# A change to a kernel

A Trainium2 kernel in raw Bass. Each change is traced through the code before it is run; then its result is given, and at the end why.

## The inputs

From the reference program:

~~~python
D_MODEL = 1024
BATCH = 1
SEQ = 256
DEPTH = 2
HEAD_DIM = 64
RMS_EPS = 1e-6
ROPE_THETA = 10000.0
Q_BLOCK = 128
N_BRANCHES = 3
BRANCH_WIDTH = 512
SSM_WIDTH = BRANCH_WIDTH
SSM_GROUP = 16
SSM_GROUPS = SSM_WIDTH // SSM_GROUP
SSM_STATE = 64
DT_MIN = 0.001
DT_MAX = 0.1
NSA_HEADS = 8
NSA_KV_HEADS = 2
NSA_GROUP = NSA_HEADS // NSA_KV_HEADS
NSA_WIDTH = NSA_HEADS * HEAD_DIM
NSA_KV_COLS = 3 * 2 * NSA_KV_HEADS * HEAD_DIM
NSA_GATE_COLS = 3 * NSA_HEADS
CMP_LEN = 32
CMP_STRIDE = 16
CMP_HIDDEN = 128
SEL_LEN = 64
SEL_TOPK = 16
WINDOW = 512
FORCE_BONUS = 1e6
SB_HEADS = 8
SB_WIDTH = SB_HEADS * HEAD_DIM
D_FF = 2816
CONV_WIDTH = 3
IN_WIDTH = SSM_WIDTH + NSA_WIDTH + NSA_KV_COLS + NSA_GATE_COLS + 3 * SB_WIDTH + N_BRANCHES * D_MODEL
kernel_name = "hybrid_s5_nsa_stickbreak_gated_merge"
~~~

The reference program's inputs, by name, type and shape:

~~~text
x: float32 [1, 256, 1024]
norm_mix: float32 [2, 1024]
w_in: float32 [2, 1024, 6424]
ssm_lam_re: float32 [2, 32, 64]
ssm_lam_im: float32 [2, 32, 64]
ssm_log_step: float32 [2, 32]
ssm_b_re: float32 [2, 32, 64, 16]
ssm_b_im: float32 [2, 32, 64, 16]
ssm_c_re: float32 [2, 32, 16, 64]
ssm_c_im: float32 [2, 32, 16, 64]
ssm_d: float32 [2, 32, 16]
ssm_w_glu: float32 [2, 512, 512]
cmp_w1_k: float32 [2, 32, 64, 128]
cmp_w2_k: float32 [2, 128, 64]
cmp_pos_k: float32 [2, 32, 64]
cmp_w1_v: float32 [2, 32, 64, 128]
cmp_w2_v: float32 [2, 128, 64]
cmp_pos_v: float32 [2, 32, 64]
w_branch: float32 [2, 3, 512, 1024]
w_out: float32 [2, 1024, 1024]
norm_ffn: float32 [2, 1024]
ffn_w_up: float32 [2, 1024, 5632]
ffn_conv_w: float32 [2, 3, 5632]
ffn_conv_b: float32 [2, 5632]
ffn_w_down: float32 [2, 2816, 1024]
norm_final: float32 [1024]
~~~

## The kernel

This version passes the check below. Parts that the changes do not touch are left out, as marked.

~~~python
from contextlib import ExitStack
import concourse.bass as bass
from concourse import mybir
F32 = mybir.dt.float32
F32R = mybir.dt.float32r
ALU = mybir.AluOpType
ACT = mybir.ActivationFunctionType
AX = mybir.AxisListType.X
P = 128
D = 1024
T = 256
DEPTH = 2
KD = D // P
NT = T // P
# ... lines 15 to 124 left out
def constants():
# ... lines 126 to 137 left out
    for t in range(NT):
# ... lines 139 to 149 left out
class Tally:
    def __init__(self, sem, name, per_round, start=0, rounds=DEPTH):
        self.sem, self.name, self.per_round, self.start, self.made = sem, name, per_round, start, 0
        self.total = per_round * rounds
    def up(self, n=1):
        self.made += n
        return n
    def last(self):
        return self.start + self.made
    def at(self, r, k):
        return r * self.per_round + (self.start + k)
def build(nc, x, norm_mix, w_in, ssm_lam_re, ssm_lam_im, ssm_log_step, ssm_b_re, ssm_b_im,
# ... lines 162 to 164 left out
    with ExitStack() as ctx:
# ... lines 166 to 170 left out
        def sem(name, per_round=0, start=0, rounds=DEPTH):
# ... lines 172 to 176 left out
        xr = sb("xr", [P, NT, D])
# ... lines 178 to 183 left out
        mr = sb("mr", [P, NT, D])
        rstd = sb("rstd", [P, NT])
        ssum = sb("ssum", [P, NT, 2])
        sbias = sb("sbias", [P, NT])
# ... lines 188 to 198 left out
        vn = sb("vn", [P, NT, 2, P])
        ng = sb("ng", [P, NT, 3 * HEADS])
# ... lines 201 to 207 left out
        ginv = sb("ginv", [P, NT, 3 * HEADS])
# ... lines 209 to 214 left out
        sbv = sb("sbv", [P, NT, CH])
# ... lines 216 to 218 left out
        s5p = sb("s5p", [P, 18, DEPTH * ST])
# ... lines 220 to 262 left out
        gates = gate[:, :, :].rearrange("p a b -> p (a b)").rearrange("p (n t d) -> p n t d", n=3, t=NT)
        xn = gates[:, 2]
        g_next, g_ffn = gates[:, 1, 0], gates[:, 1, 1]
        glu_w = tab[:, 0].rearrange("p t c -> p (t c)").rearrange("p (k n) -> p k n", k=JC)
        def cmp_w(r):
            return (mr, xn)[r].rearrange("p a b -> p (a b)").rearrange("p (a e) -> p a e", e=P)
# ... lines 269 to 283 left out
        x_in = [sem(f"x_in{i}") for i in range(NT)]
        g_in = [sem(f"g_in{i}", 16) for i in range(2)]
        setup = sem("setup")
        passed = sem("passed")
        out_sent = sem("out_sent")
# ... lines 289 to 308 left out
        x_ready = sem("x_ready", 4, -4, 2 * DEPTH)
        sq_done = sem("sq_done", 4, 0, 2 * DEPTH + 1)
        bias_ready = sem("bias_ready", 2, 0, 2 * DEPTH + 1)
        last_scale = sem("last_scale", 0)
        last_gain = sem("last_gain", 0)
        last_rows = sem("last_rows", 0)
        root_ready = sem("root_ready", 2, 0, 2 * DEPTH + 1)
        xn_ready = sem("xn_ready", 4, 0, 2 * DEPTH + 1)
        xn_ready.total -= 1
# ... lines 318 to 339 left out
        dve_step = sem("dve_step")
# ... lines 341 to 394 left out
        down_done = sem("down_done", 4)
# ... lines 396 to 439 left out
        od = out.rearrange("b (t p) d -> p (b t) d", p=P)
        def half(h):
            return slice(CH * h, CH * h + CH)
        last_g = gates[:, 0, 1, half(1)]
        def order(n, t, h):
            return 1 + (2 * h + t if n % 2 else 2 * t + h)
# ... lines 446 to 451 left out
        def of_layers(ap):
            return ap.rearrange("p (l r) -> p l r", l=DEPTH)
# ... lines 454 to 456 left out
        square, cs2, sn2 = th, kk, red
# ... lines 458 to 465 left out
        def _(sp):
            sp.dma_start(xr[:, 0, :], xd[:, 0, :]).then_inc(x_in[0].sem, 16)
            sp.dma_start(kon[:, K_ID:K_ID + P], consts[:, K_ID:K_ID + P]).then_inc(ident_in.sem, 16)
            sp.dma_start(xr[:, 1, :], xd[:, 1, :]).then_inc(x_in[1].sem, 16)
            sp.wait_ge(setup.sem, 1)
            sp.sem_inc(passed.sem, 1)
            sp.dma_start(stP[L_RE:L_RE + DEPTH * ST, :], ssm_lam_re.rearrange("l (t w) p -> (l t) (w p)", w=2))\
                .then_inc(lam_in.sem, 16)
            sp.dma_start(stP[L_IM:L_IM + DEPTH * ST, :], ssm_lam_im.rearrange("l (t w) p -> (l t) (w p)", w=2))\
                .then_inc(lam_in.sem, 16)
            for l in range(DEPTH):
# ... lines 477 to 486 left out
            def load(l, i):
# ... lines 488 to 491 left out
                sp.sem_inc(passed.sem, 1)
# ... lines 493 to 513 left out
                else:
                    b, h = at
                    dst = dst.rearrange("p (k n) -> p k n", k=JC)
                    w = row(w_branch, l)[:, b, :, half(h)]
# ... lines 518 to 530 left out
            def load_ffn(l, i, part, c, turn=0, times=1):
# ... lines 532 to 534 left out
                sp.sem_inc(passed.sem, 1)
# ... lines 536 to 545 left out
            def load_rows(l):
                sp.wait_ge(params_free.sem, params_free.at(l, 0))
                sp.sem_inc(passed.sem, 1)
                par_in(stA[A_D:A_D + 4, :], row(ssm_d, l).rearrange("l (k g) i -> (l k) (g i)", k=4))
                for pos, own, st, swap in ((cmp_pos_k, A_PK, stA, A_PKS), (cmp_pos_v, A_PV, stB, B_PVS)):
                    src = row(pos, l).rearrange("l (a b) d -> (l a) b d", b=2)
                    par_in(stA[own:own + L2, :].rearrange("a (b d) -> a b d", b=2), src)
                    dst = st[swap:swap + L2, :].rearrange("a (b d) -> a b d", b=2)
                    for b in range(2):
                        par_in(dst[:, b:b + 1, :], src[:, 1 - b:2 - b, :])
                cw = row(ffn_conv_w, l)
                par_in(stB[B_W0:B_W0 + 2 * FT, :], cw[:, 0, :].rearrange("l (k p) -> (l k) p", p=P))
                par_in(stB[B_W1:B_W1 + 2 * FT, :], cw[:, 1, :].rearrange("l (k p) -> (l k) p", p=P))
                par_in(stC[C_W2:C_W2 + 2 * FT, :], cw[:, 2, :].rearrange("l (k p) -> (l k) p", p=P))
                par_in(stC[C_B:C_B + 2 * FT, :], row(ffn_conv_b, l).rearrange("l (k p) -> (l k) p", p=P))
            def load_mats(l):
                for r, w in enumerate((ssm_b_re, ssm_b_im)):
                    mat_in(bnat[:, r], row(w, l).rearrange("l (t w) p i -> (w p) (l t) i", w=2))
                for r, w in enumerate((ssm_c_re, ssm_c_im)):
                    mat_in(cnat[:, r], row(w, l).rearrange("l (j q) i p -> (q i) (l j) p", j=JC))
                for r, w in enumerate((cmp_w2_k, cmp_w2_v)):
                    mat_in(w2[:, r], row(w, l).rearrange("l e d -> (l e) d"))
            def load_pairs():
                for q in range(4):
                    for n in range(2):
                        r = HD * (q % 2) + 32 * n
                        sp.dma_start(in_pairs[r:r + 32, q // 2::2, :],
                                     uT[32 * q:32 * q + 32, :, HT * (1 - n):HT * (1 - n) + HT])\
                            .then_inc(pairs_in.sem, pairs_in.up(16))
            for l in range(DEPTH):
                load(l, 0)
                load(l, 1)
                load(l, 2)
                if l == 0:
# ... lines 580 to 594 stand in the diff
                        for n in (U_U, U_U + 1):
                            sp.wait_ge(unit_out[n % 2].sem, unit_out[n % 2].at(l, n // 2 + 1))
                        sp.wait_ge(par_turned.sem, par_turned.at(l, 3))
                        sp.sem_inc(passed.sem, 1)
                        load_pairs()
                    if i == 10:
                        sp.wait_ge(h_turned.sem, h_turned.at(l, 4))
                        sp.sem_inc(passed.sem, 1)
                        load_cmp(l, 1)
                    if i == I_Y + 4:
                        u = U_GLU - 1
                        sp.wait_ge(unit_out[u % 2].sem, unit_out[u % 2].at(l, u // 2 + 1))
                        sp.sem_inc(passed.sem, 1)
                        sp.dma_start(g_ffn, row(norm_ffn, l).broadcast_to([P, D]))\
                            .then_inc(g_in[0].sem, g_in[0].up(16))
                        after = norm_mix[l + 1:l + 2, :] if l < DEPTH - 1 else norm_final.rearrange("(o d) -> o d", o=1)
                        sp.dma_start(g_next, after.broadcast_to([P, D])).then_inc(g_in[1].sem, g_in[1].up(16))
                    if i == I_Y + 2:
                        sp.wait_ge(h5_ready.sem, h5_ready.at(l, ST // 2))
                        sp.sem_inc(passed.sem, 1)
                        sp.dma_start(glu_w, row(ssm_w_glu, l).rearrange("l (k p) n -> p (l k) n", p=P))\
                            .then_inc(glu_in.sem, glu_in.up(16))
                i = C_FFN
                load_ffn(l, i, "gate", 0)
                load_ffn(l, i + 1, "value", 0)
                load_ffn(l, i + 2, "gate", 1)
                load_ffn(l, i + 3, "value", 1)
                load_ffn(l, i + 4, "down", 0)
                if l + 1 < DEPTH:
                    load_rows(l + 1)
                    load_mats(l + 1)
                i += 5
                with sp.Fori(0, LOOP) as j:
                    for e in range(2):
                        for n, part in enumerate(("gate", "value", "down")):
                            c = j * 2 + (1 + e if part == "down" else 2 + e)
                            load_ffn(l, i + 3 * e + n, part, c, j, LOOP)
                i += 6 * LOOP
                load_ffn(l, i, "gate", STEPS - 1)
                load_ffn(l, i + 1, "value", STEPS - 1)
# ... lines 635 to 648 stand in the diff
            def mm(o, a, b, start, stop):
                return nc.tensor.matmul(o, a, b, start=start, stop=stop, skip_group_check=True)
            def tiles(n, lhs, rhs, kt, halves=(0, 1)):
                for m in halves:
                    for k in range(kt):
                        ins = mm(pj[n % 2][:, T * m:T * m + T], lhs(m, k), rhs(k), k == 0, k == kt - 1)
                if 1 in halves:
                    ins.then_inc(unit_done.sem, unit_done.up())
            def piece(l, s, o, turn=0):
                pe.wait_ge(w_lo.sem, w_lo.at(l, s + 1) + turn)
                hi, lo = (w[:, s % SPLIT, :].rearrange("p (k n) -> p k n", k=KD) for w in (wh, wl))
                for k in range(KD):
                    mm(o, hi[:, k, :], hh[:, k, :], k == 0, False)
                    mm(o, hi[:, k, :], hl[:, k, :], False, False)
                    ins = mm(o, lo[:, k, :], hh[:, k, :], False, k == KD - 1)
                return ins
            def across(l, s, t, o, first, n, start, stop):
                hi, lo = (w[:, s % SPLIT, 0:2 * n].rearrange("p (k n) -> p k n", k=2) for w in (wh, wl))
# ... lines 667 to 672 left out
            def wide(l, s, r, n, first, at=None):
                pe.wait_ge(w_lo.sem, w_lo.at(l, s + 1))
                for t in range(NT):
# ... lines 676 to 698 left out
            def turn_normed(n, t):
                for h in range(2):
                    pe.wait_ge(xn_ready.sem, xn_ready.at(n, 2 * t + h + 1))
                    turn(xn, t, h)
# ... lines 703 to 736 left out
            for h in range(2):
                mm(first_gain[h], ones_row, g_next[0:1, half(h)], True, True).then_inc(g_spread.sem, 1)
            pe.wait_ge(ident_in.sem, 16)
            for l in range(DEPTH):
# ... lines 741 to 749 left out
                for t in range(NT):
# ... lines 751 to 829 left out
                def cmp_out(r):
                    pe.wait_ge(hid_ready.sem, hid_ready.at(l, r + 1))
                    for s in range(2):
# ... lines 833 to 835 left out
                        else:
                            for t in range(NT):
# ... lines 838 to 841 left out
                def cmp_scores():
                    pe.wait_ge(kc_ready.sem, kc_ready.at(l, 1))
                    for i in range(4):
                        for t in range(NT):
                            c = 16 * (NT * i + t)
# ... lines 847 to 1000 left out
                pe.sem_inc(params_free.sem, 1)
                pe.wait_ge(b_split.sem, b_split.at(l, 5))
                for h in range(2):
                    for e in range(2):
                        for t in range(NT):
# ... lines 1006 to 1008 left out
                for h in range(2):
                    for r in range(4 - 2 * h):
                        first = 2 * r + JC if r < 2 else 2 * r - JC
                        wide(l, S_OUT + 4 * h + r, r, U_OUT + 2 * h, first,
                             [5 + 2 * (r // 2) + t for t in range(NT)] if h == 0 else None)
                        if h == 0 and r < 2:
                            turn_merged(l, r, 1)
                for t in range(NT):
# ... lines 1017 to 1044 left out
                def up(s, n, turn=0, times=1):
                    pe.wait_ge(unit_out[n % 2].sem, unit_out[n % 2].at(l, n // 2) + turn * 2)
                    for m in range(2):
                        pe.wait_ge(w_lo.sem, w_lo.at(l, s + m + 1) + turn * TURN)
                        hi, lo = (w[:, (s + m) % SPLIT, :].rearrange("p (k n) -> p k n", k=KD) for w in (wh, wl))
                        o = pjs[n % 2][:, m, :].rearrange("p (c t) -> p c t", c=2)
                        if s == S_FFN and m == 0:
                            first_rows(1, 0)
                            first_rows(1, 1)
                        for k in range(KD if s > S_FFN else 0):
                            mm(o, hi[:, k, :], h2[:, :, k, :], k == 0, False)
                        for k in range(KD):
                            ins = mm(o[:, 0, :], lo[:, k, :], hh[:, k, :], False, k == KD - 1)
                        ins.then_inc(w_used.sem, 1)
                        w_used.made += times
                def down(s, k, t, h, start, stop):
                    o, c = across_banks[2 * t + h][:, :], slice(T * k + P * t, T * k + P * t + P)
                    hi, lo = (w[:, (s + k) % SPLIT, half(h)] for w in (wh, wl))
# ... lines 1063 to 1065 left out
                def dn(s, c, turn=0, times=1):
                    pe.wait_ge(a_split.sem, a_split.at(l, c + 1) + turn * 2)
                    for k in range(2):
                        pe.wait_ge(w_lo.sem, w_lo.at(l, s + k + 1) + turn * TURN)
                        for t in range(NT):
# ... lines 1071 to 1088 left out
                if l + 1 < DEPTH:
# ... lines 1090 to 1095 left out
                for t in range(NT):
# ... lines 1097 to 1106 left out
                pe.sem_inc(w_used.sem, w_used.up())
        @block.scalar
        def _(a):
            A = nc.scalar.activation
            a.dma_start(g_next[0:1, :], norm_mix[0:1, :]).then_inc(g_row.sem, 16)
            def square(n, t, h):
                if n:
                    a.wait_ge(x_ready.sem, x_ready.at(n, order(n, t, h)))
                else:
                    a.wait_ge(x_in[t].sem, 16)
                A(xn[:, t, half(h)], xr[:, t, half(h)], ACT.Square, accum_out=ssum[:, t, h:h + 1])\
                    .then_inc(sq_done.sem, sq_done.up())
            def root(n, t):
                a.wait_ge(bias_ready.sem, bias_ready.at(n, t + 1))
                a.wait_ge(sq_done.sem, sq_done.at(n, order(n, t, 1)))
                A(rstd[:, t:t + 1], ssum[:, t, 1:2], ACT.Sqrt, bias=sbias[:, t:t + 1], scale=1.0 / D)\
                    .then_inc(root_ready.sem, root_ready.up())
            def turned_hi(l, n, t, h, k):
                a.wait_ge(h_turned.sem, h_turned.at(l, n))
                A(turned(hh, t, k), turned_bank(t, h), ACT.Copy).then_inc(h_hi.sem, h_hi.up())
            def load_root():
                A(one[:, 0:1], one[:, 1:2], ACT.Sqrt)
            def copy_out(l, n, dst, func=ACT.Copy, scale=1.0, src=None):
# ... lines 1130 to 1133 left out
                A(dst, src, func, scale=scale).then_inc(unit_out[n % 2].sem, unit_out[n % 2].up())
# ... lines 1135 to 1141 left out
            def split_hi(l, s, turn=0, times=1):
                i = PIECES[s][0]
                a.wait_ge(landed[i % RING].sem, chunk_at(l, i) + turn * 32)
                if kind_of(i) == "branch" and i < I_Y + 2:
                    a.wait_ge(upper_in[i - I_Y].sem, upper_in[i - I_Y].at(l, 16))
                if i < len(SIDES):
                    a.wait_ge(pair_in[i].sem, pair_in[i].at(l, 16 * SIDES[i]))
                a.wait_ge(w_used.sem, w_used.at(l, s + 1 - SPLIT) + turn * TURN)
                src, dst = piece_from(s, wh)
                A(dst, src, ACT.Copy).then_inc(w_hi.sem, 1)
                w_hi.made += times
            def spread_c():
                a.wait_ge(mats_in.sem, mats_in.at(0, 16 * 6))
                a.wait_ge(consts_in.sem, 16)
                for c, mask in enumerate((K_PAR, K_NPAR)):
                    for w in range(2):
                        ins = A(cx[:, c, :, STATES * w:STATES * w + STATES], cnat[:, c], ACT.Copy,
                                scale=kon[:, mask + w:mask + w + 1])
                    ins.then_inc(cx_ready.sem, cx_ready.up())
            def operands_out(l, step, banks):
                for h in range(2):
# ... lines 1163 to 1165 left out
                    A(dst, banks[h].rearrange("p (j q) -> p j q", j=JC), ACT.Copy).then_inc(bc_ready.sem, bc_ready.up())
            a.wait_ge(setup.sem, 5)
            for l in range(DEPTH):
                load_root()
                n = 2 * l
                if l:
                    split_hi(l, 0)
                    operands_out(l, 0, (bO, bY))
                square(n, 0, 0)
                square(n, 0, 1)
                root(n, 0)
                if l:
                    split_hi(l, 1)
                    split_hi(l, 2)
                    turned_hi(l, 1, 0, 0, 0)
                    turned_hi(l, 2, 0, 1, JC)
                square(n, 1, 0)
                square(n, 1, 1)
                if l:
                    operands_out(l, 1, (bO, bY))
                root(n, 1)
# ... lines 1187 to 1198 stand in the diff
                        .then_inc(step_exp.sem, 1)
                    a.wait_ge(ang_ready.sem, 1)
                    A(mag, lrs, ACT.Exp).then_inc(mag_ready.sem, 1)
                split_hi(l, 3)
                split_hi(l, 4)
                if l:
                    operands_out(l, 2, (bO, bY))
                if l == 0:
                    a.wait_ge(ang_ready.sem, 2)
                    A(sn, red, ACT.Sin)
                    A(sh, red, ACT.Sin, scale=0.5).then_inc(sin_ready.sem, 1)
                for t in range(NT):
                    w, k = summed(U_VG + t)
                    a.wait_ge(w.sem, w.at(l, k))
                    A(vn[:, t, :, :].rearrange("p b c -> p (b c)"), pj[t][:, 0:2 * P], ACT.Copy)
                    A(ng[:, t, :], pj[t][:, 2 * P:VG], ACT.Copy).then_inc(unit_out[t].sem, unit_out[t].up())
                    split_hi(l, 5 + t)
                for t in range(NT):
                    a.wait_ge(unit_out[t].sem, unit_out[t].at(l, 1))
                A(ng[:, :, :], ng[:, :, :], ACT.Tanh, scale=0.5).then_inc(ng_ready.sem, ng_ready.up())
                for n, dst in enumerate((kr[:, 0:2, :], kr[:, 2:4, :], qr[:, 0:2, :], qr[:, 2:4, :],
                                         uT[:, 0:2, :], uT[:, 2:4, :]), U_K):
                    split_hi(l, 2 * n + 3)
# ... lines 1222 to 1228 left out
                    split_hi(l, 2 * n + 4)
                    if n < U_U:
                        swap_halves(l, n, dst)
                    if n == U_Q:
                        a.wait_ge(par_turned.sem, par_turned.at(l, 3))
                        A(par[:, :, :], bY[:, 0:3 * P].rearrange("p (n c) -> p n c", n=3), ACT.Copy)\
                            .then_inc(par_ready.sem, par_ready.up())
                def branch_hi(dst, src):
                    A(hh[:, dst, :], src, ACT.Copy).then_inc(b_hi.sem, b_hi.up())
                def softplus(k):
                    w = sbw[k % 2][:, :, 0:384]
                    a.wait_ge(z_exp.sem, z_exp.at(l, k + 1))
                    A(w, w, ACT.Ln, bias=1.0).then_inc(z_ln.sem, z_ln.up())
                for q in range(SLOTS):
                    f = q // 2
                    if q in SPLIT_AT:
                        split_hi(l, SPLIT_AT[q])
                    if q == GATE_LATE + 1:
                        for t in range(NT):
                            n = U_FILL + f - 2 + t
                            a.wait_ge(unit_out[n % 2].sem, unit_out[n % 2].at(l, n // 2 + 1))
                            o = gates[:, 0, t, half(1)]
                            A(o, o, ACT.Tanh, scale=0.5).then_inc(late_gate.sem, late_gate.up())
                    if q - 1 in NSA_V and NSA_V[q - 1] % 2:
                        m = NSA_V[q - 1]
                        a.wait_ge(v_done.sem, v_done.at(l, m + 1))
                        A(oN[:, m // 2, :], bY[:, T:2 * T], ACT.Copy).then_inc(on_ready.sem, on_ready.up())
                    if q in NSA_C:
# ... lines 1257 to 1261 left out
                        A(pT[:, r % 3 // 2, :], bO[:, :], ACT.Copy).then_inc(t_ready.sem, t_ready.up())
                    if q in NSA_X:
# ... lines 1264 to 1266 left out
                        for s in range(2):
                            for b in range(2):
                                p = pr[:, m % 2, s, w * b:w * b + w]
                                n = 2 * s + b
                                ins = A(p, p, ACT.Exp, bias=nm[:, m % 2, n:n + 1], scale=-1.0,
                                        accum_out=sm[:, m % 2, n:n + 1])
                        ins.then_inc(s_exp.sem, s_exp.up())
                    if q in NSA_R:
# ... lines 1275 to 1277 left out
                        for s in range(2):
                            for b in range(2):
                                p = pr[:, m % 2, s, w * b:w * b + w]
                                n = 2 * s + b
                                ins = A(p, p, ACT.Copy, scale=rg[:, m % 2, n:n + 1])
                        ins.then_inc(s_prob.sem, s_prob.up())
                    if q in SB_M:
                        k = SB_M[q]
                        a.wait_ge(r_done.sem, r_done.at(l, k + 1))
                        for e in range(2):
                            ins = A(sbw[k % 2][:, e, 0:384], (bA, bB)[e][:, 0:384], ACT.Exp)
                        ins.then_inc(w_exp.sem, w_exp.up())
                    if q in SB_A:
# ... lines 1291 to 1297 left out
                        for e in range(2):
                            ins = A(w[:, e, :], (bA, bB)[e][:, 0:384], ACT.Abs)
                        ins.then_inc(z_abs.sem, z_abs.up())
                        a.wait_ge(z_abs.sem, z_abs.at(l, k + 1))
                        A(w, w, ACT.Exp, scale=-1.0).then_inc(z_exp.sem, z_exp.up())
                        softplus(k)
                    if q % 2:
                        kind, *at = FILL[f]
                        if kind == "sbq":
                            copy_out(l, U_FILL + f, sbq[:, 2 * at[0]:2 * at[0] + 2, :], scale=SCALE)
                        elif kind == "sbk":
                            copy_out(l, U_FILL + f, sbk[:, 2 * at[0]:2 * at[0] + 2, :])
                        elif kind == "sbv":
                            for t in range(at[0] * NT):
# ... lines 1312 to 1316 left out
                        elif kind == "gate":
                            b, i = at
                            for t in range((i % 2 if q != GATE_LATE else 0) * NT):
                                copy_out(l, U_FILL + f - 1 + t, gates[:, b, t, half(i // 2)], ACT.Tanh, 0.5)
                    if q == GELU:
                        a.wait_ge(y_used.sem, y_used.at(l, JC))
                        A(yT[:, :, :], yT[:, :, :], ACT.Gelu_apprx_tanh).then_inc(y_ready.sem, y_ready.up())
# ... lines 1324 to 1335 left out
                    if q in CMP_HID:
                        r = CMP_HID.index(q)
                        a.wait_ge(hq_done.sem, hq_done.at(l, r + 1))
                        A(hp[:, r, :], (bA, bB)[r][:, 0:P], ACT.Copy).then_inc(hq_out.sem, hq_out.up())
                    if q - 1 in CMP_HID:
                        r = CMP_HID.index(q - 1)
                        a.wait_ge(hid_done.sem, hid_done.at(l, r + 1))
                        A(hid[:, r, 0:2 * NC].rearrange("p (g n) -> p g n", g=2),
                          (bA, bB)[r][:, P:P + 32].rearrange("p (g n) -> p g n", g=2)[:, :, 0:NC], ACT.Gelu_apprx_tanh)\
                            .then_inc(hid_ready.sem, hid_ready.up())
                    if q == CMP_OUT[0]:
                        a.wait_ge(kc_done.sem, kc_done.at(l, 1))
                        A(kc[:, 0:NC], bO[:, 0:NC], ACT.Copy).then_inc(kc_ready.sem, kc_ready.up())
                    if q == CMP_S + 1:
                        a.wait_ge(cs_ready.sem, cs_ready.at(l, 1))
                        A(cP, cS, ACT.Exp, scale=SCALE).then_inc(ce_ready.sem, ce_ready.up())
                    if q == CMP_OUT[1]:
                        a.wait_ge(kc_done.sem, kc_done.at(l, 2))
                        for r in range(0, P, 32):
                            ins = A(vc[r:r + NC, r // 32, :], bB[r:r + NC, 64:64 + HD], ACT.Copy)
# ... lines 1356 to 1358 left out
                    if q == CMP_T + 1:
                        a.wait_ge(pc_done.sem, pc_done.at(l, 1))
                        A(pcT[:, :, :], bO[:, :].rearrange("p (i t) -> p i t", i=4), ACT.Copy)\
                            .then_inc(pc_ready.sem, pc_ready.up())
                for s in range(S_Y + 10, S_OUT + 2):
                    split_hi(l, s)
                load_root()
                for t in range(NT):
                    turned_hi(l, 5 + t, t, 0, JC)
                split_hi(l, S_OUT + 2)
                for t in range(NT):
                    turned_hi(l, 7 + t, t, 1, 0)
                    split_hi(l, S_OUT + 3 + t)
                n = 2 * l + 1
                for t in range(NT):
                    split_hi(l, S_OUT + 5 + t)
                    square(n, t, 0)
                split_hi(l, S_OUT + 7)
                split_hi(l, S_FFN)
                square(n, 0, 1)
                root(n, 0)
                split_hi(l, S_FFN + 1)
                turned_hi(l, 9, 0, 0, 0)
                square(n, 1, 1)
                root(n, 1)
# ... lines 1384 to 1386 left out
                split_hi(l, S_FFN + 2)
                def lows(n, turn=0, times=1):
                    t, k = summed(n)
                    a.wait_ge(t.sem, t.at(l, k) + turn * TURN)
                    A(ups[n % 2], pjs[n % 2][:, :, T:2 * T], ACT.Copy).then_inc(lows_out.sem, 1)
                    lows_out.made += times
                def conv(n, e, tile, turn=0, times=1):
                    a.wait_ge(up_done.sem, up_done.at(l, n - U_FFN + 1) + turn * 4)
                    for m in range(2):
                        ins = A(cv[:, e, T * m:T * m + T], pjs[n % 2][:, m, 0:T], ACT.Identity,
                                bias=par[:, 2, bass.ds(tile + (C_B + m), 1)],
                                scale=par[:, 2, bass.ds(tile + (C_W2 + m), 1)])
                    ins.then_inc(cv_last.sem, 1)
                    cv_last.made += times
                def ffn_step(c, cc, turn=0, times=1):
                    s = ffn_piece(cc)
                    if cc != 1:
                        split_hi(l, s + 3, turn, times)
                    lows(U_FFN + 2 * cc, turn, times)
                    split_hi(l, s + 4, turn, times)
# ... lines 1407 to 1409 left out
                    split_hi(l, s + 5, turn, times)
                    lows(U_FFN + 2 * cc + 1, turn, times)
                    if cc < STEPS - 1:
                        split_hi(l, s + 6, turn, times)
# ... lines 1414 to 1416 left out
                    A(cv[:, 0, :], cv[:, 0, :], ACT.Silu).then_inc(sg_ready.sem, 1)
                    sg_ready.made += times
                    if cc == STEPS - 1:
                        split_hi(l, s + 6)
                    if cc:
                        split_hi(l, s + 7, turn, times)
                    if 0 < cc < STEPS - 1:
                        split_hi(l, s + 8, turn, times)
                    if cc == 0:
                        split_hi(l, ffn_piece(1) + 3)
                    a.wait_ge(a_ready.sem, a_ready.at(l, cc + 1) + turn * 2)
                    if cc:
                        a.wait_ge(w_used.sem, w_used.at(l, s + 6) + turn * TURN)
                    A(ah[:, :], aT[:, cc % 2, :], ACT.Copy).then_inc(a_hi.sem, 1)
                    a_hi.made += times
                ffn_step(0, 0)
                ffn_step(1, 1)
                with a.Fori(0, LOOP) as j:
                    ffn_step(j * 2 + 2, 2, j, LOOP)
                    ffn_step(j * 2 + 3, 3, j, LOOP)
# ... lines 1437 to 1449 stand in the diff
            nc.vector.memset(ones_row, 1.0).then_inc(ones_set.sem, 1)
            for part in (stP, stA, stB, stC):
                nc.vector.memset(part, 0.0).then_inc(setup.sem, 1)
            nc.vector.memset(one[:, :], 1.0).then_inc(setup.sem, 1)
            nc.vector.memset(cE[:, :, :], 0.0)
            nc.vector.memset(vc[:, :, :], 0.0)
            v.sem_inc(w_lo.sem, w_lo.start)
            v.sem_inc(w_used.sem, w_used.start)
            v.sem_inc(params_free.sem, 1)
            v.sem_inc(unit_out[0].sem, 1)
            v.sem_inc(unit_out[1].sem, 1)
            v.sem_inc(a_split.sem, a_split.start)
            def split_lo(l, s, turn=0, times=1):
                v.wait_ge(w_hi.sem, w_hi.at(l, s + 1) + turn * TURN)
                src, dst = piece_from(s, wl)
                hi = piece_from(s, wh)[1]
                TT(dst, src, hi.bitcast(F32), ALU.subtract).then_inc(w_lo.sem, 1)
                w_lo.made += times
            def norm_bias(n, t):
                v.wait_ge(sq_done.sem, sq_done.at(n, order(n, t, 0)))
                TS(sbias[:, t:t + 1], ssum[:, t, 0:1], 1.0 / D, EPS, ALU.mult, ALU.add)\
                    .then_inc(bias_ready.sem, bias_ready.up())
            def norm_scale(n, t):
                v.wait_ge(root_ready.sem, root_ready.at(n, t + 1))
                return nc.vector.reciprocal(rstd[:, t:t + 1], rstd[:, t:t + 1])
            def norm_rows(n, t):
                norm_scale(n, t).then_inc(dve_step.sem, dve_step.up())
                v.wait_ge(dve_step.sem, dve_step.last())
                norm_gain(n, t)
            def norm_gain(n, t, halves=(0, 1)):
                g, gain = (g_in[0], g_ffn) if n % 2 else (g_in[1], g_next)
                if n:
                    v.wait_ge(g.sem, g.at(n // 2, 16 if n % 2 else 0))
                for h in halves:
                    if n == 0:
                        v.wait_ge(g_spread.sem, h + 1)
                    STT(xn[:, t, half(h)], xr[:, t, half(h)], rstd[:, t:t + 1], gain[:, half(h)] if n else first_gain[h],
                        ALU.mult, ALU.mult)\
                        .then_inc(xn_ready.sem, xn_ready.up())
# ... lines 1489 to 1492 left out
            def x_down(l, t, h):
                v.wait_ge(down_done.sem, down_done.at(l, 2 * t + h + 1))
                xq = xr[:, t, half(h)]
                TT(xq, xq, across_banks[2 * t + h][:, :], ALU.add).then_inc(x_ready.sem, x_ready.up())
            def x_out(l, t, h):
# ... lines 1498 to 1500 left out
                xq = xr[:, t, half(h)]
                STT(xq, pj[t][:, :], 0.5, xq, ALU.mult, ALU.add).then_inc(unit_out[t].sem, unit_out[t].up())
                v.wait_ge(unit_out[t].sem, unit_out[t].at(l, n // 2 + 1))
                v.sem_inc(x_ready.sem, x_ready.up())
            def gate_unit(b, i):
                return U_FILL + FILL.index(("gate", b, i))
            def merge(l, n, b, q):
# ... lines 1508 to 1514 left out
                if b == 1:
                    dst = mr[:, t, half(h)]
# ... lines 1517 to 1521 left out
                STT(dst, gates[:, b, t, half(h)], 1.0, pj[t][:, :], ALU.add, ALU.mult)\
                    .then_inc(unit_out[n % 2].sem, unit_out[n % 2].up())
            def stepped(ins):
                ins.then_inc(dve_step.sem, dve_step.up())
                v.wait_ge(dve_step.sem, dve_step.last())
            def angles():
                v.wait_ge(lam_ready.sem, 1)
                v.wait_ge(step_exp.sem, 1)
                TT(lrs, lam[:, L_RE:L_RE + DEPTH * ST], step, ALU.mult)
                TT(th, lam[:, L_IM:L_IM + DEPTH * ST], step, ALU.mult).then_inc(ang_ready.sem, 1)
# ... lines 1532 to 1539 left out
            def turns():
                lr, li = lam[:, L_RE:L_RE + DEPTH * ST], lam[:, L_IM:L_IM + DEPTH * ST]
# ... lines 1542 to 1549 left out
            def factors():
                lr, li = lam[:, L_RE:L_RE + DEPTH * ST], lam[:, L_IM:L_IM + DEPTH * ST]
                TT(den, lr, lr, ALU.mult)
                TT(square, mag, mag, ALU.mult)
# ... lines 1554 to 1575 left out
            def table(tmp, lo, hi, first, last):
                m = hi - lo
                tc, tn = tab[:, 0, lo:hi, :], tab[:, 1, lo:hi, :]
                for e in range(first, last):
# ... lines 1580 to 1592 left out
                TT(bb[:, 0], bb[:, 0], bbt[:, 1], ALU.subtract)
                TT(bb[:, 1], bb[:, 1], bbt[:, 0], ALU.add).then_inc(b_made.sem, 1)
            for l in range(DEPTH):
                n = 2 * l
                if l:
                    split_lo(l, 0)
                    x_down(l - 1, 0, 0)
                    x_down(l - 1, 0, 1)
                norm_bias(n, 0)
                norm_rows(n, 0)
                if l == 0:
                    v.wait_ge(lam_in.sem, 64)
                    for w in range(DEPTH):
                        rows = slice(L_ST + 32 * w, L_ST + 32 * w + ST)
                        nc.vector.tensor_copy(
                            stP[rows, :].rearrange("t (w p) -> t w p", w=2),
                            lstep[rows, :].rearrange("t (w o) -> t w o", o=1).broadcast_to([ST, 2, HD]))\
                            .then_inc(step_row.sem, 1)
# ... lines 1611 to 1619 stand in the diff
                norm_rows(n, 1)
# ... lines 1621 to 1632 stand in the diff
                if l:
                    s5_diagonal(l, bX[0])
                if l == 0:
                    turns()
                split_lo(l, 5)
                if l == 0:
                    factors()
                split_lo(l, 6)
                if l == 0:
                    table(tmp_d, 0, ST, 0, 3)
                split_lo(l, 7)
                if l == 0:
                    table(tmp_d, 0, ST, 3, 4)
                split_lo(l, 8)
                if l == 0:
                    s5_b()
                split_lo(l, 9)
                if l == 0:
# ... lines 1651 to 1671 left out
                for n, dst in enumerate((kr[:, 0:2, :], kr[:, 2:3, :], qr[:, 0:2, :], qr[:, 2:4, :])):
# ... lines 1673 to 1677 left out
                    TT(r2, r2, sin_b.broadcast_to([P, m, T]), ALU.mult).then_inc(dve_step.sem, dve_step.up())
                    v.wait_ge(dve_step.sem, dve_step.last())
# ... lines 1680 to 1689 left out
                def branch_lo(dst, src):
                    v.wait_ge(b_hi.sem, b_split.last() + 1)
# ... lines 1692 to 1696 left out
                def cmp_softmax():
# ... lines 1698 to 1700 left out
                    cmask = kon[:, K_CMASK:K_CMASK + 16 * NT].rearrange("p (o t c) -> p o t c", o=1, t=NT)
                    for s in range(2):
                        raw = (bA, bO)[s][:, 0:8 * NSA].rearrange("p (i t c) -> p i t c", i=4, c=16)
                        ins = TT(cS.rearrange("p (i s t) c -> p i s t c", i=4, s=2)[:, :, s, :, :],
                                 raw[:, :, :, 0:NC], cmask[:, :, :, 0:NC].broadcast_to([P, 4, NT, NC]), ALU.add)
                    ins.then_inc(dve_step.sem, dve_step.up())
                    v.wait_ge(dve_step.sem, dve_step.last())
                    nc.vector.tensor_reduce(cm[:, 0, :], cS, AX, ALU.max).then_inc(dve_step.sem, dve_step.up())
                    v.wait_ge(dve_step.sem, dve_step.last())
                    TS(cm[:, 0, :], cm[:, 0, :], 0.1 * NEG, None, ALU.max).then_inc(dve_step.sem, dve_step.up())
                    v.wait_ge(dve_step.sem, dve_step.last())
                    TT(cS, cS, per_key(0), ALU.subtract).then_inc(cs_ready.sem, cs_ready.up())
                    v.wait_ge(ce_ready.sem, ce_ready.at(l, 1))
                    nc.vector.tensor_reduce(cm[:, 1, :], cP, AX, ALU.add).then_inc(dve_step.sem, dve_step.up())
                    v.wait_ge(dve_step.sem, dve_step.last())
                    TS(cm[:, 1, :], cm[:, 1, :], 1e-30, None, ALU.max).then_inc(dve_step.sem, dve_step.up())
                    v.wait_ge(dve_step.sem, dve_step.last())
                    nc.vector.reciprocal(cm[:, 1, :], cm[:, 1, :]).then_inc(dve_step.sem, dve_step.up())
                    v.wait_ge(dve_step.sem, dve_step.last())
                    g0 = ng[:, :, :].rearrange("p t (s i b) -> p i s t b", s=2, b=3)
                    TT(cm[:, 2, :].rearrange("p (i s t) -> p i s t", i=4, s=2),
                       cm[:, 1, :].rearrange("p (i s t) -> p i s t", i=4, s=2), g0[:, :, :, :, 0], ALU.mult)\
                           .then_inc(dve_step.sem, dve_step.up())
                    v.wait_ge(dve_step.sem, dve_step.last())
                    TT(cP, cP, per_key(2), ALU.mult).then_inc(cp_ready.sem, cp_ready.up())
                def nsa_max(m):
# ... lines 1727 to 1730 left out
                    v.sem_inc(passed.sem, 1)
# ... lines 1732 to 1748 left out
                def s5_turn(p):
# ... lines 1750 to 1760 left out
                    TT(z[:, 1], products[:, 0, :, 1, :], products[:, 1, :, 0, :], ALU.subtract)\
                        .then_inc(dve_step.sem, dve_step.up())
                    return dve_step.last()
                def s5_scan(p, made):
                    v.wait_ge(dve_step.sem, made)
                    for e in range(2):
                        decay = tiles_of(square, l)[:, 2 * p + e:2 * p + e + 1].broadcast_to([P, P])
# ... lines 1768 to 1774 left out
                for q in range(SLOTS):
# ... lines 1776 to 1787 left out
                    if q == GATE_LATE:
                        for t in range(NT):
# ... lines 1790 to 1792 left out
                            nc.vector.tensor_copy(gates[:, 0, t, half(1)], pj[t][:, :])\
# ... lines 1794 to 1825 left out
                    if q in OS_SPLIT:
# ... lines 1827 to 1830 left out
                        TS(o, o, 0.5, 0.5, ALU.mult, ALU.add).then_inc(dve_step.sem, dve_step.up())
                        v.wait_ge(dve_step.sem, dve_step.last())
# ... lines 1833 to 1842 left out
                for t in range(NT):
# ... lines 1844 to 1846 left out
                for t in range(NT):
# ... lines 1848 to 1850 left out
                for t in range(NT):
# ... lines 1852 to 1858 left out
                norm_rows(n, 0)
                x_out(l, 1, 1)
                turned_lo(l, 9, 0, 0, 0)
                norm_rows(n, 1)
# ... lines 1863 to 1904 left out
                        split_lo(l, s + 6)
                    elif cc:
                        split_lo(l, s + 7, turn, times)
                    if 0 < cc < STEPS - 1:
                        split_lo(l, s + 8, turn, times)
                    if cc == 0:
                        split_lo(l, ffn_piece(1) + 3)
                    v.wait_ge(a_hi.sem, a_hi.at(l, cc + 1) + turn * 2)
                    TT(al[:, :], aT[:, cc % 2, :], ah[:, :].bitcast(F32), ALU.subtract).then_inc(a_split.sem, 1)
                    a_split.made += times
                    if cc == STEPS - 1:
                        split_lo(l, s + 7)
                ffn_step(0, 0)
                ffn_step(1, 1)
                with v.Fori(0, LOOP) as j:
                    ffn_step(j * 2 + 2, 2, j, LOOP)
                    ffn_step(j * 2 + 3, 3, j, LOOP)
                ffn_step(STEPS - 1, STEPS - 1)
# ... lines 1923 to 1938 stand in the diff
            def stepped(ins):
                ins.then_inc(pool_step.sem, pool_step.up())
                g.wait_ge(pool_step.sem, pool_step.last())
            def spread_c(l):
                g.wait_ge(mats_in.sem, mats_in.at(l, 16 * 6))
                for c, mask in enumerate((K_PAR, K_NPAR)):
                    for w in range(2):
                        m = kon[:, mask + w:mask + w + 1].rearrange("p (a b) -> p a b", a=1)
                        ins = TT(cx[:, c, :, STATES * w:STATES * w + STATES], cnat[:, c],
                                 m.broadcast_to([P, JC, STATES]), ALU.mult)
                    ins.then_inc(cx_ready.sem, cx_ready.up())
            def spread(ap, l, n):
                for c in range(2):
                    for w in range(2):
                        m = kon[:, K_HALF + w:K_HALF + w + 1].rearrange("p (a b) -> p a b", a=1)
                        ins = TT(bx[:, c, :, n, GCH * w:GCH * w + GCH], ap[:, c], m.broadcast_to([P, ST, GCH]), ALU.mult)
                return ins
            def spread_b(l):
# ... lines 1957 to 1974 left out
            def table(l, lo, hi, first, last):
# ... lines 1976 to 1980 left out
                for e in range(first, last):
# ... lines 1982 to 1991 left out
            for l in range(DEPTH):
# ... lines 1993 to 2007 left out
                def add_merged(k, n):
# ... lines 2009 to 2011 left out
                    m = mr[:, k % 2, half(k % 4 // 2)]
# ... lines 2013 to 2038 left out
                def diagonal(ap):
                    d = ap.rearrange("p h (b t) -> p (h b) t", b=2)[:, :, 0:P]
                    g.sem_inc(passed.sem, 1)
# ... lines 2042 to 2068 left out
                if l + 1 < DEPTH:
                    product(0)
                    spread_c(l + 1)
                    product(1)
                    spread_b(l + 1)
                    for j in range(LOOP):
                        product(2, j)
                        if j == 0:
                            products_ab(l + 1)
                            sums_ab()
                            spread_ab(l + 1)
                        else:
                            table(l + 1, *((0, ST, 4, 5), (0, 8, 6, 7), (8, ST, 6, 7))[j - 1])
                        product(3, j)
                        if j < LOOP - 1:
                            table(l + 1, *((0, ST, 0, 4), (0, 8, 5, 6), (8, ST, 5, 6))[j])
                    tab_ready.up()
                    g.sem_inc(tab_ready.sem, 1)
                else:
                    product(0)
                    product(1)
# ... lines 2090 to 2099 stand in the diff
    import numpy as np
    import concourse.bacc as bacc
    from concourse.bass_utils import run_bass_kernel_spmd
    names = ["x", "norm_mix", "w_in", "ssm_lam_re", "ssm_lam_im", "ssm_log_step", "ssm_b_re", "ssm_b_im",
             "ssm_c_re", "ssm_c_im", "ssm_d", "ssm_w_glu", "cmp_w1_k", "cmp_w2_k", "cmp_pos_k",
             "cmp_w1_v", "cmp_w2_v", "cmp_pos_v", "w_branch", "w_out", "norm_ffn", "ffn_w_up",
             "ffn_conv_w", "ffn_conv_b", "ffn_w_down", "norm_final"]
    nc = bacc.Bacc("TRN2", target_bir_lowering=False, num_devices=1)
    arrays, args = {}, []
    for name in names + ["consts"]:
        a = constants() if name == "consts" else np.ascontiguousarray(inputs[name])
        arrays[f"in_{name}"] = a
        args.append(nc.dram_tensor(f"in_{name}", a.shape, mybir.dt.from_np(a.dtype), kind="ExternalInput").ap())
    args.append(nc.dram_tensor("out", (1, T, D), F32, kind="ExternalOutput").ap())
    build(nc, *args)
    r = run_bass_kernel_spmd(nc, [arrays], core_ids=[0])
    return r.results[0]["out"]
~~~

## The check

Each version is built for the chip and then run in the instruction-level simulator with its race detector on. The run must end, and the outputs must be finite and agree with the reference within bounds. A version can fail by a data race, a semaphore race, a deadlock, NaN or inf, wrong values, a read of memory that it has not written, or a refusal by the build. The simulator fills memory that was never written with NaN and refuses most reads of bytes that still belong to an earlier tile. The race detector takes semaphore waits and drains, with what follows from them, as order. Queue order serves between TensorE's matmuls and transposes, except in the row-tile case below; on another engine it does not order a compute instruction's write after an earlier compute instruction's read, whatever the distance. It also counts as data races, when nothing orders them, two engines on one PSUM bank and 32-partition quadrant, reads included; two matmuls from different row tiles of one tiling mode into one bank and quadrant; and two Pool instructions in which different Q7 cores both read or both write the same 16 partitions, the cores being counted from each operand's start partition. A wait on an engine's compute instruction covers its earlier compute instructions. Most reads of SBUF or PSUM bytes last written under another tensor's name are refused, padding included.

## Change 1, to the kernel above

~~~diff
--- before.py
+++ after.py
@@ -580,15 +580,15 @@
                     sp.dma_start(kon[:, P:K_ALL], consts[:, P:K_ALL]).then_inc(consts_in.sem, 16)
                 load(l, 3)
                 if l == 0:
-                    sp.wait_ge(setup.sem, 5)
-                    load_rows(0)
+                    load_mats(0)
                 load(l, 4)
-                if l == 0:
-                    load_mats(0)
                 if l == 0:
                     load_cmp(l, 0)
                 for i in range(5, C_FFN):
                     load(l, i)
+                    if l == 0 and i == 5:
+                        sp.wait_ge(setup.sem, 5)
+                        load_rows(0)
                     if l and i == 5:
                         load_cmp(l, 0)
                     if i == I_U + 5:
@@ -635,14 +635,13 @@
                 load_ffn(l, i + 2, "down", STEPS - 2)
                 load_ffn(l, i + 3, "down", STEPS - 1)
             n = 2 * DEPTH
-            for t in range(NT):
-                for h in range(2):
-                    if t and h:
-                        sp.wait_ge(last_rows.sem, 1)
-                    else:
-                        sp.wait_ge(xn_ready.sem, xn_ready.at(n, 2 * t + h + 1))
-                    sp.sem_inc(passed.sem, 1)
-                    sp.dma_start(od[:, t, half(h)], xn[:, t, half(h)]).then_inc(out_sent.sem, 16)
+            for t, h in ((0, 1), (0, 0), (1, 0), (1, 1)):
+                if t == 0 and h:
+                    sp.wait_ge(last_rows.sem, 1)
+                else:
+                    sp.wait_ge(xn_ready.sem, xn_ready.at(n, t + h + 1))
+                sp.sem_inc(passed.sem, 1)
+                sp.dma_start(od[:, t, half(h)], xn[:, t, half(h)]).then_inc(out_sent.sem, 16)
             sp.wait_ge(out_sent.sem, 64)
         @block.tensor
         def _(pe):
@@ -1187,12 +1186,11 @@
                 if l == 0:
                     turned_hi(l, 1, 0, 0, 0)
                     turned_hi(l, 2, 0, 1, JC)
-                    split_hi(l, 0)
+                    for s in range(3):
+                        split_hi(l, s)
                 turned_hi(l, 3, 1, 0, 0)
                 turned_hi(l, 4, 1, 1, JC)
                 if l == 0:
-                    split_hi(l, 1)
-                    split_hi(l, 2)
                     a.wait_ge(lam_turned.sem, 1)
                     A(lam, bO[:, 0:L_ST], ACT.Copy).then_inc(lam_ready.sem, 1)
                     A(of_layers(step), bO[:, L_ST:P].rearrange("p (l r) -> p l r", l=DEPTH)[:, :, 0:ST], ACT.Exp)\
@@ -1437,13 +1435,15 @@
                 ffn_step(STEPS - 1, STEPS - 1)
             load_root()
             n = 2 * DEPTH
-            for t in range(NT):
-                square(n, t, 0)
-                square(n, t, 1)
-                root(n, t)
+            square(n, 0, 0)
+            square(n, 0, 1)
+            root(n, 0)
             a.wait_ge(last_gain.sem, 1)
             a.wait_ge(last_scale.sem, 1)
-            A(xn[:, 1, half(1)], last_g, ACT.Copy, scale=rstd[:, 1:2]).then_inc(last_rows.sem, 1)
+            A(xn[:, 0, half(1)], last_g, ACT.Copy, scale=rstd[:, 0:1]).then_inc(last_rows.sem, 1)
+            square(n, 1, 0)
+            square(n, 1, 1)
+            root(n, 1)
         @block.vector
         def _(v):
             TT, TS, STT = nc.vector.tensor_tensor, nc.vector.tensor_scalar, nc.vector.scalar_tensor_tensor
@@ -1611,9 +1611,9 @@
                 if l:
                     x_down(l - 1, 1, 0)
                     turned_lo(l, 1, 0, 0, 0)
+                    split_lo(l, 1)
                     x_down(l - 1, 1, 1)
                     turned_lo(l, 2, 0, 1, JC)
-                    split_lo(l, 1)
                 norm_bias(n, 1)
                 if l:
                     split_lo(l, 2)
@@ -1621,12 +1621,11 @@
                 if l == 0:
                     turned_lo(l, 1, 0, 0, 0)
                     turned_lo(l, 2, 0, 1, JC)
-                    split_lo(l, 0)
+                    for s in range(3):
+                        split_lo(l, s)
                 turned_lo(l, 3, 1, 0, 0)
                 turned_lo(l, 4, 1, 1, JC)
                 if l == 0:
-                    split_lo(l, 1)
-                    split_lo(l, 2)
                     angles()
                 for s in range(3, 5):
                     split_lo(l, s)
@@ -1923,16 +1922,17 @@
             n = 2 * DEPTH
             for h in range(2):
                 x_down(DEPTH - 1, 0, h)
+            v.wait_ge(g_in[1].sem, g_in[1].at(n // 2, 0))
+            v.wait_ge(x_ready.sem, x_ready.at(n, order(n, 0, 1)))
+            TT(last_g, xr[:, 0, half(1)], g_next[:, half(1)], ALU.mult).then_inc(last_gain.sem, 1)
             norm_bias(n, 0)
-            norm_scale(n, 0).then_inc(dve_step.sem, dve_step.up())
+            norm_scale(n, 0).then_inc(last_scale.sem, 1)
             for h in range(2):
                 x_down(DEPTH - 1, 1, h)
-            v.wait_ge(dve_step.sem, dve_step.last())
+            v.wait_ge(last_scale.sem, 1)
+            norm_gain(n, 0, (0,))
             norm_bias(n, 1)
-            norm_gain(n, 0)
-            norm_scale(n, 1).then_inc(last_scale.sem, 1)
-            v.wait_ge(last_scale.sem, 1)
-            norm_gain(n, 1, (0,))
+            norm_rows(n, 1)
         @block.gpsimd
         def _(g):
             TT = nc.gpsimd.tensor_tensor
@@ -2090,10 +2090,6 @@
                     with g.Fori(0, LOOP) as j:
                         product(2, j, LOOP)
                         product(3, j, LOOP)
-            n = 2 * DEPTH
-            g.wait_ge(g_in[1].sem, g_in[1].at(n // 2, 0))
-            g.wait_ge(x_ready.sem, x_ready.at(n, order(n, 1, 1)))
-            TT(last_g, xr[:, 1, half(1)], g_next[:, half(1)], ALU.mult).then_inc(last_gain.sem, 1)
         off = [(t.name, t.made, t.total) for t in tallies if t.per_round and t.made != t.total]
         assert not off, off
 def kernel(**inputs):
~~~

### Trace

1. The hunks, in order.
 - SP, layer 0 loads: `load_mats(0)` moves before `load(l, 4)`. `load_rows(0)`, with its `setup` wait, moves after `load(l, 5)`. Buffers: bnat, cnat, w2, stA, stB, stC.
 - SP tail: output order becomes (0,1), (0,0), (1,0), (1,1), with `xn_ready` index `t + h + 1`.
 - ACT layer 0: `split_hi` 1 and 2 move ahead of `turned_hi` 3 and 4.
 - ACT tail: the Copy now makes `xn[:, 0, half(1)]` and sits between the two tiles.
 - DVE layer 1: `split_lo(l, 1)` moves ahead of `x_down(l - 1, 1, 1)`.
 - DVE layer 0: `split_lo` 1 and 2 move ahead of `turned_lo` 3 and 4.
 - DVE tail: it writes `last_g` from `xr[:, 0, half(1)]`, and `last_scale` moves to tile 0.
 - Pool tail: the product into `last_g` is removed.

2. Does `load_mats(0)` need `setup >= 5`? Setup increments 1 to 4 come from the memsets of stP, stA, stB and stC, and the fifth from `one`. `load_mats` writes bnat, cnat and w2, none of which those memsets name. SP has already passed `sp.wait_ge(setup.sem, 1)`. The reader `spread_c` waits `mats_in.at(0, 16 * 6)`, the full six DMAs, so a partial count cannot release it. The allocations of these names are left out; nothing printed aliases them.

3. Does the late `load_rows(0)` still follow the memsets? The line `sp.wait_ge(setup.sem, 5)` moved with it, and `params_free` is raised once by `v.sem_inc(params_free.sem, 1)`, after the memsets and with no wait before it. The DMAs into stA, stB and stC are therefore ordered after the zero fills.

4. Can the late rows close a cycle? `load(0, 4)` and `load(0, 5)` may wait for a free ring slot, hence for early splits. ACT reaches splits 0, 1 and 2 right after `turned_hi` 2, then `lam_turned`. That one uses stP rows, loaded much earlier by SP. The first printed need of the parameter rows on ACT is `if n == U_Q`, after the earlier units. On SP it is the `par_turned` wait inside `if i == I_U + 5`, which stands after the new call at `i == 5`, provided I_U is not negative. The PE position of the parameter transpose and the body of `load` are left out. If PE waited for the rows before the units that free the slot of chunk 5, a cycle would arise. The printed lines show no such wait, so this stays a residual risk.

5. ACT layer 0 order: squares, roots, `turned_hi` 1 and 2, `split_hi` 0, 1, 2, `turned_hi` 3, 4. `split_hi(0, s)` waits `w_used.at(l, s + 1 - SPLIT)`. With SPLIT at least 3, s = 2 asks no more than the start credit given by `v.sem_inc(w_used.sem, w_used.start)`. Is SPLIT at least 3? In layer 1, `split_hi(l, 2)` precedes `turned_hi(l, 1, ...)`. A unit of layer 1 needs hh, so piece 0 could not be used before that point; a SPLIT of 2 would already hang there. That settles the slot count. The chunks for these pieces come from `landed` waits. Loads 0 to 2 precede everything moved, though the PIECES map is left out.

6. DVE layer 0: `turned_lo` 1, 2, then `split_lo` 0, 1, 2, then `turned_lo` 3, 4. Each `split_lo` waits `w_hi` 1, 2, 3 above the base. ACT raises those before it waits for `h_turned` 3, so ACT and DVE run in matching order. PE's waits for turned banks 1 and 2 are served first by both engines. The low-half write into wl follows ACT's `w_used` wait through `w_hi`.

7. DVE layer 1: `turned_lo(l, 1)`, `split_lo(l, 1)`, `x_down(l - 1, 1, 1)`. ACT issues `split_hi(l, 1)` and `split_hi(l, 2)` before `turned_hi(l, 1)`, and before `square(n, 1, 0)`. The low split thus depends on nothing that `x_down(…, 1, 1)` produces. `w_lo` is still raised in piece order 0, 1, 2. `square(n, 1, 1)` merely waits a little longer. No loop appears.

8. DVE tail counts, n = 4. `x_ready.at(4, order(4, 0, 1))` = 16 + (-4 + 2) = 14. Rounds before give 12, and the two `x_down` of tile 0 give 14. The wait is met by completed DVE writes, so reading `xr[:, 0, half(1)]` is ordered. The other source waits `g_in[1].at(2, 0)` = 32, two full DMAs; both halves of g_next have landed. All three operands are SBUF, one quadrant start, and fp32.

9. Is the DVE write to `last_g` = `gates[:, 0, 1, half(1)]` ordered after old readers? Layer 1's branch merge reads it on DVE and increments `unit_out`; later `x_out` waits a newer `unit_out` value on DVE. ACT's Tanh into it precedes that merge through its semaphore. Any Pool access hidden in `add_merged` must precede the output projection, hence `down_done`. xn lies in `gates[:, 2]`, g_next in `gates[:, 1, 0]`; neither overlaps.

10. ACT tail. `square(n, 0, 0)` and `square(n, 0, 1)` wait for 13 and 14; `root(n, 0)` waits bias 1 and `sq_done` 2. DVE's `norm_bias(n, 0)` waits only `sq_done` 1. Then `norm_scale(n, 0)` waits root 1 and raises `last_scale`. ACT waits `last_gain` and `last_scale`, both made without any further ACT work: no deadlock. The Copy overwrites the square's junk in `xn[:, 0, half(1)]`; the `sq_done` wait in `root` covers that write. The reciprocal of `rstd[:, 0]` is complete by `last_scale`, so the ScalarE pointer operand is not stale. Only SP reads that half afterwards.

11. Remaining DVE tail. `x_down` on tile 1 gives 15 and 16. `v.wait_ge(last_scale.sem, 1)` covers the reciprocal before `norm_gain(n, 0, (0,))`, avoiding the stale scalar that the Trainium skill's VectorE page on DRAIN warns of. `xn[:, 0, half(0)]` was squared under `sq_done` 1, already waited. `norm_bias(n, 1)` waits `sq_done` 3; ACT reaches it after `last_rows`. `norm_rows(n, 1)` waits root 2, covering both tile 1 squares, then steps through `dve_step`. Both halves follow.

12. Counts. `xn_ready` gets 1 + 2 = 3 in the last round, 19 in all, equal to 4·5 - 1. SP waits: (0,0) is 1, (1,0) is 2, (1,1) is 3, and (0,1) takes `last_rows`. Each names exactly its writer. `out_sent` reaches 64. Tallies `sq_done` 4, `bias_ready` 2 and `root_ready` 2 per round are unchanged; `dve_step` is self-counted.

13. Pool: its only removed waits guarded its own product. ACT's `last_gain` has one remaining source, DVE. The values agree: half 1 of tile 0 is xr·g·rstd.

14. Weighing: every count and operand on the printed lines closes. The riskiest new access is DVE's write of `last_g`, closed by `v.wait_ge(x_ready.sem, x_ready.at(n, order(n, 0, 1)))` and the chain behind it. The late `load_rows(0)` leaves a possible hang in unprinted PE lines. The forecast is a pass.

Verdict before the run: it passes the check (chance of passing: 79 in 100).

### Result

The version passed the check. It also gave the right result on a Trainium2 chip.

## Why change 1 passed

A near version failed with a data race:

~~~text
RaceCondition: Single-core race (core 0)
READ(xr) without proper synchronization with prior op WRITE(xr) which is DVE instruction #1121, but this READ is only synchronized with DVE instructions through #1119.
Prior Instruction I-9179 : DVE TensorTensor wait:S[down_done]>=6 out=[dt.float32@xr_set+512:[[2048, 128], [1, 512]]] in=[dt.float32@xr_set+512:[[2048, 128], [1, 512]], dt.float32@bX_set+512:[[1024, 128], [1, 512]]] op=AluOpType.add  update:S[x_ready]++1
[cut]
~~~

From that version to this one:

~~~diff
--- before.py
+++ after.py
@@ -1924,4 +1924,5 @@
                 x_down(DEPTH - 1, 0, h)
             v.wait_ge(g_in[1].sem, g_in[1].at(n // 2, 0))
+            v.wait_ge(x_ready.sem, x_ready.at(n, order(n, 0, 1)))
             TT(last_g, xr[:, 0, half(1)], g_next[:, half(1)], ALU.mult).then_inc(last_gain.sem, 1)
             norm_bias(n, 0)
~~~

The riskiest change is moving the product into `last_g` from Pool to DVE. There it directly follows `x_down(DEPTH - 1, 0, h)`, whose h = 1 call writes the same `xr[:, 0, half(1)]`. DVE issue order does not make that write visible.

The deciding rule is in the Trainium skill's VectorE page on DRAIN: the flush does not make a same-engine read after write safe. The message applies the same rule.

The line that keeps it right is `v.wait_ge(x_ready.sem, x_ready.at(n, order(n, 0, 1)))`. With n = 4, order is 2 and the value is 16 - 4 + 2 = 14. Twelve increments come from earlier rounds and the last two from the tile 0 `x_down` calls.

The near version lacks only this line. Its message names the write: a DVE add at `xr_set+512` waiting for `down_done` 6, which is `x_down(1, 0, 1)`, while the read is synchronized only through #1119. The reader is cut from the message; it is likely the `last_g` product. `g_in[1]` says nothing about `xr`.

In the kernel before the change, Pool's `g.wait_ge(x_ready.sem, x_ready.at(n, order(n, 1, 1)))` gave the order for tile 1. This version's chip result was right; the near version on a chip is not run.

The trace in hindsight. The forecast was right. Step 8 decided it: it worked out 14 for the `x_ready` wait and matched it to the two completed `x_down` writes. Steps 10 to 12 also hold: squares at 13 and 14, `xn_ready` at 19, and `out_sent` at 64. Step 4 left a possible hang from the late `load_rows(0)`; the finished run settles that for this build. Step 6 guessed at unprinted PE waits, and step 9 leaned on left-out parts of `merge`, `x_out` and `add_merged`. The pass agrees with both but does not show those lines.

To carry over. When an operation moves onto the engine that produces its operand, check that an explicit drain or a wait that covers the producer stands between the two, for instance a wait on the producer's own completion count or on that of a later compute instruction of the engine. On VectorE, queue order does not supply that, nor does a wait on another operand's semaphore that says nothing about the producer, as `g_in[1]` here.
